# A change to a kernel

A Trainium2 kernel in Tile. Each change is traced through the code before it is run; then its result is given, and at the end why.

## The inputs

From the reference program:

~~~python
D_MODEL = 1024
BATCH = 1
SEQ = 128
DEPTH = 2
DEC_BATCH = 1
DEC_SEQ = 1024
PAST_LEN = 128
GRID_W = 64
N_ATT = (DEPTH + 1) // 2
N_CONV = DEPTH // 2
H_DIFF = 4
DH_DIFF = 64
DIFF_QK = H_DIFF * 2 * DH_DIFF
DIFF_V = H_DIFF * 2 * DH_DIFF
H_MLA = 8
Q_LORA = 256
KV_LORA = 128
QK_NOPE = 64
QK_ROPE = 32
V_MLA = 64
ATT_IN = 2 * DIFF_QK + DIFF_V + Q_LORA + KV_LORA + QK_ROPE
ATT_SPLITS = [DIFF_QK, 2 * DIFF_QK, 2 * DIFF_QK + DIFF_V, 2 * DIFF_QK + DIFF_V + Q_LORA,
              2 * DIFF_QK + DIFF_V + Q_LORA + KV_LORA]
ATT_OUT = DIFF_V + H_MLA * V_MLA
CONV_CH = 512
CONV_WIDTH = 31
POOL_CH = 512
POOL_WINDOWS = (2, 4, 8, 16)
POOL_GROUPS = len(POOL_WINDOWS)
POOL_GC = POOL_CH // POOL_GROUPS
CONV_IN = 2 * CONV_CH + POOL_CH
CONV_OUT = CONV_CH + POOL_CH
D_FF = 4 * D_MODEL
ROPE_BASE = 10000.0
Q_BLOCK = 128
NORM_EPS = 1e-5
DEEPNORM_ALPHA = (2 * DEPTH) ** 0.25
DEEPNORM_BETA = (8 * DEPTH) ** -0.25
kernel_name = 'hybrid_diffattn_mla_conformer_pool_dit'
~~~

The reference program's inputs, by name, type and shape:

~~~text
x_prompt: float32 [1, 128, 1024]
x_sample: float32 [1, 1024, 1024]
cache_diff_k: float32 [1, 1, 128, 4, 128]
cache_diff_v: float32 [1, 1, 128, 4, 128]
cache_mla_ckv: float32 [1, 1, 128, 128]
cache_mla_krope: float32 [1, 1, 128, 32]
c: float32 [1, 1024]
c_ctx: float32 [1024]
w_ada: float32 [2, 1024, 6144]
b_ada: float32 [2, 6144]
ln_mix_g: float32 [2, 1024]
ln_mix_b: float32 [2, 1024]
ln_mlp_g: float32 [2, 1024]
ln_mlp_b: float32 [2, 1024]
w_mlp_in: float32 [2, 1024, 4096]
w_mlp_out: float32 [2, 4096, 1024]
w_att_in: float32 [1, 1024, 1952]
w_uq: float32 [1, 256, 768]
w_ukv: float32 [1, 128, 1024]
q_norm_g: float32 [1, 256]
kv_norm_g: float32 [1, 128]
lam_q1: float32 [1, 64]
lam_k1: float32 [1, 64]
lam_q2: float32 [1, 64]
lam_k2: float32 [1, 64]
diff_norm_g: float32 [1, 128]
w_att_out: float32 [1, 1024, 1024]
w_conv_in: float32 [1, 1024, 1536]
conv_w: float32 [1, 31, 512]
conv_b: float32 [1, 512]
conv_norm_g: float32 [1, 512]
conv_norm_b: float32 [1, 512]
w_pool: float32 [1, 4, 128, 128]
pool_scale: float32 [1, 512]
w_conv_out: float32 [1, 1024, 1024]
~~~

## The kernel

This version passes the check below. Parts that the changes do not touch are left out, as marked.

~~~python
import math
from contextlib import ExitStack, contextmanager
import numpy as np
import concourse.bass as bass
import concourse.tile as tile
from concourse import mybir
from concourse.masks import make_identity
from concourse._compat import with_exitstack
F32 = mybir.dt.float32
F32R = mybir.dt.float32r
AF = mybir.ActivationFunctionType
ALU = mybir.AluOpType
# ... lines 13 to 28 left out
CW = 31
PADL = 15
POOLW = (2, 4, 8, 16)
def rope_table():
# ... lines 33 to 38 left out
    for half in (16, 8):
        r, c = ang(row, half).astype(np.float64), ang(col, half).astype(np.float64)
        outs.append(np.concatenate([np.cos(r), np.cos(r), np.cos(c), np.cos(c)], 1))
        outs.append(np.concatenate([-np.sin(r), np.sin(r), -np.sin(c), np.sin(c)], 1))
    return np.concatenate(outs, 1).astype(np.float32)
def pool_table():
    out = np.zeros((4, 4, 8), np.float32)
    for g, w in enumerate(POOLW):
        for e, (n, t0) in enumerate(((SEQ_S, 0), (SEQ_S, SEQ_S - 8), (P, 0), (P, P - 8))):
            t = np.arange(t0, t0 + 8)
            lo = np.maximum(t - w // 2, 0)
# ... lines 50 to 56 stand in the diff
    PE, ACT, DVE, POOL, SP = nc.tensor, nc.scalar, nc.vector, nc.gpsimd, nc.sync
    ST = {"a": ACT, "p": POOL, "s": SP}[CFG["st"]]
    LD = {"a": ACT, "p": POOL, "s": SP}[CFG["ld"]]
    dbg = dbg or {}
    def hi(eng, out, src):
        if eng == "a":
            ACT.copy(out, src)
        elif eng == "p":
            POOL.tensor_scalar(out, src, 1.0, 0.0, op0=ALU.mult, op1=ALU.add)
        else:
            DVE.tensor_copy(out, src)
    def lo(eng, out, src, h):
# ... lines 69 to 76 left out
    class Pipe:
        def __init__(self):
            self.gens = []
        def add(self, g, skip=0):
            if next(g, self) is not self:
                self.gens.append([g, skip])
        def step(self):
            left = []
            for it in self.gens:
# ... lines 86 to 89 left out
                left.append(it)
# ... lines 91 to 94 left out
    def run_all(g):
        for _ in g:
            pass
    class Order:
# ... lines 99 to 101 left out
        def __init__(self, bufs, rings={}):
# ... lines 103 to 110 left out
        def has(self, op):
            for b in op["take"]:
                if b in self.free:
                    if self.free[b] < op["take"].count(b):
                        return False
                else:
                    _, r, ids, _ = self.slots(b)
# ... lines 118 to 120 left out
        def take(self, op):
            for b in op["take"]:
# ... lines 123 to 135 left out
        def add(self, eng, ns, fn, deps=(), take=(), give=(), prio=None):
            op = dict(eng=eng, ns=ns, fn=fn, need=[d for d in deps if d is not None], take=take, give=give,
                      prio=(len(self.ops) if prio is None else prio, len(self.ops)), end=None)
            self.ops.append(op)
            return op
        def ready(self, op):
# ... lines 142 to 144 left out
        def emit(self, spare=None):
            todo = {}
            for op in sorted(self.ops, key=lambda p: p["prio"]):
                todo.setdefault(op["eng"], []).append(op)
            until = {e: 0 for e in todo}
            now, done, left = 0, [], len(self.ops)
            while left:
# ... lines 152 to 156 left out
                for e, ops in todo.items():
                    if until[e] > now:
                        later.append(until[e])
                        continue
                    for op in ops[: self.AHEAD]:
                        at = self.ready(op)
                        if at is None:
                            continue
                        if at > now:
                            later.append(at)
                            continue
                        if any(b in short for b in op["take"]) or not self.has(op):
                            short.update(op["take"])
# ... lines 170 to 177 left out
                    self.take(op)
                    op["end"] = until[e] = now + op["ns"]
                    done.append(op)
                    later.append(op["end"])
                    op["fn"]()
                if spare:
                    later.append(now + 100)
# ... lines 185 to 193 left out
    big = ctx.enter_context(tc.tile_pool(name="big", bufs=6))
    rawp = ctx.enter_context(tc.tile_pool(name="rawp", bufs=2))
    def raw_tile(name):
        return rawp.tile([P, 1024], F32, tag="raw", name=name)
    def phase(es, side):
        def mk(nm, b, **k):
            if "space" not in k:
                k["side"] = side
            return es.enter_context(tc.tile_pool(name=nm, bufs=b, reuse_waits="tile", **k))
        return mk
    wcount = [0]
    def load_w(src, pool, mid=None, engs=("a", "v"), name="w", keep=None, kept=None):
        n = wcount[0]
        wcount[0] += 1
        raw = raw_tile(f"raw{n}")
# ... lines 209 to 211 left out
        hi(engs[0], w[:, 0], raw)
        if kept is not None:
            SP.dma_start(out=w[:, 1].bitcast(F32), in_=kept)
        else:
            lo(engs[1], w[:, 1], raw, w[:, 0])
# ... lines 217 to 281 left out
        DVE.tensor_tensor(out=lpr, in0=lq[:, 0::2, :], in1=lq[:, 1::2, :], op=ALU.mult)
        ls = sp.tile([P, 2], F32, name="ls")
        DVE.tensor_reduce(out=ls, in_=lpr, axis=AX.X, op=ALU.add)
        le = sp.tile([P, 2], F32, name="le")
        ACT.activation(le, ls, AF.Exp)
        DVE.tensor_tensor(out=lam, in0=le[:, 0:1], in1=le[:, 1:2], op=ALU.subtract)
        DVE.tensor_scalar(lam, lam, float(LAM_INIT), None, op0=ALU.add)
# ... lines 289 to 292 left out
    def ada(l, s, h, sp, psm, pst, engs, raws=None, rb=3, ab_=1, between=None):
        c0 = s * D + h * 512
        def raw_half(name):
            return raws.tile([P, 1024], F32, tag="raw", bufs=rb, name=name) if raws else raw_tile(name)
# ... lines 297 to 302 left out
        for k2 in range(4):
# ... lines 304 to 308 left out
            for _ in range(CFG["bt"]) if between else ():
# ... lines 310 to 332 left out
        for c in range(2) if off_pe else ():
            parts = raw_half(f"ap{l}{s}{h}{c}").rearrange("p (i n) -> p i n", i=2).bitcast(F32R)
            hi("a", parts[:, 0], acc[:, c])
            lo(CFG["qe"][2], parts[:, 1], acc[:, c], parts[:, 0])
            for i in range(2):
                PE.matmul(ps[:2, :], pick[:, c, :], parts[:, i], start=c == 0 and i == 0 and not on_pe, stop=c == 1 and i == 1)
        am = sp.tile([P, 512], F32, tag="am", bufs=ab_, name=f"am{l}{s}{h}")[:2]
        hi(CFG["qe"][3], am, ps[:2, :])
# ... lines 341 to 348 left out
        DVE.tensor_tensor(out=mt[:, :, 4 * h : 4 * h + 4], in0=pt[:, :8].rearrange("p (k c) -> p c k", k=4), in1=b, op=ALU.add)
# ... lines 350 to 355 left out
    ab = {}
    def make_ab(key, l, s_sh, s_sc, ln):
        A = const.tile([P, 2, KD], F32, name=f"A{key}")
        B = const.tile([P, 2, KD], F32, name=f"B{key}")
        DVE.tensor_scalar(A, mods[l, s_sc], 1.0, None, op0=ALU.add)
# ... lines 361 to 368 left out
        ab[key] = (A, B)
    def make_xm(key, n, src, tmp, pst, engs=("p", "v"), xb=3):
        A, B = ab[key]
        xh = big.tile([P, KD, 384], F32R, tag="big", name=f"xh_{key}{n}")
        xl = big.tile([P, KD, 384], F32R, tag="big", name=f"xl_{key}{n}")
        segs = [(0, 384, 0)] if n < 2 else [(0, 256, 0), (256, 384, 1)]
        for k in range(KD):
# ... lines 376 to 378 left out
            t = tmp.tile([P, 384], F32, tag="xt", bufs=xb, name=f"xm_{key}{n}{k}")
            for s0, s1, c in segs:
                ACT.activation(t[:, s0:s1], ps[:, s0:s1], AF.Identity, scale=A[:, c, k : k + 1], bias=B[:, c, k : k + 1])
            hi(engs[0], xh[:, k, :], t)
            lo(engs[1], xl[:, k, :], t, xh[:, k, :])
# ... lines 384 to 388 left out
        st = sp.tile([P, 2, 6], F32, tag="bst", name=f"bst{i}")
# ... lines 390 to 431 left out
        DVE.tensor_tensor(out=t1, in0=src, in1=cos, op=ALU.mult)
# ... lines 433 to 439 left out
    def load_section(wpl, c0, n, raws=None, engs=("a", "v")):
        out = []
        for k2 in range(4):
            i = wcount[0]
            wcount[0] += 1
            raw = raws.tile([P, 1024], F32, tag="raw", bufs=8, name=f"raw{i}") if raws else raw_tile(f"raw{i}")
            rv = raw.rearrange("p (m n) -> p m n", m=2)[:, :, :n]
            SP.dma_start(out=rv, in_=a["w_att_in"][0][k2 * 256 : (k2 + 1) * 256, c0 : c0 + n].rearrange("(m p) n -> p m n", p=P))
            for m in range(2):
                w = wpl.tile([P, 2, 512], F32R, tag="w", name=f"wa{i}{m}")
                hi(engs[0], w[:, 0, :n], rv[:, m])
                lo(engs[1], w[:, 1, :n], rv[:, m], w[:, 0, :n])
                out.append(w)
        return out
    def att_in_phase(x, es, wpl, ws):
        with es:
# ... lines 456 to 460 left out
            late = phase(first, "left")("ai_late", 1)
# ... lines 462 to 471 left out
            wuq = late.tile([P, 2, 2, 768], F32R, name="wuq")
            for k in range(2):
                raw = tmp.tile([P, 1024], F32, tag="qs", name=f"rawuq{k}")
                SP.dma_start(out=raw[:, :768], in_=a["w_uq"][0, k * P : (k + 1) * P, :])
                hi("a", wuq[:, 0, k, :], raw[:, :768])
                lo("v", wuq[:, 1, k, :], raw[:, :768], wuq[:, 0, k, :])
            wkv = late.tile([P, 2, 2, 512], F32R, name="wkv")
# ... lines 479 to 491 left out
            def mla_v(t, slot):
                c0 = {**{i: i * P for i in range(NS)}, "ctx": SEQ_S, "prompt": TOK}[slot]
                ps = psu.tile([P, 512], F32, tag="mm", name=f"mv{slot}")
                mm3(ps, [ckvT[:, i, c0 : c0 + P] for i in range(2)], [wkv[:, i, 1, :] for i in range(2)], True, True)
                if slot == "prompt":
                    vmp = tmp.tile([P, 512], F32, tag="stg", bufs=CFG["stg"], name="vmp")
# ... lines 498 to 511 left out
            ck = tmp.tile([P, 512], F32, tag="stg", bufs=CFG["stg"], name="ck")
            SP.dma_start(out=ck, in_=a["cache_diff_k"][0, 0].rearrange("t h d -> t (h d)"))
            cv = tmp.tile([P, 512], F32, tag="stg", bufs=CFG["stg"], name="cv")
# ... lines 515 to 521 left out
            kc = tmp.tile([P, 512], F32, tag="stg", bufs=CFG["stg"], name="kc")
# ... lines 523 to 537 left out
            kpp = late.tile([P, P], F32, name="kpp")
            def project(ws, t, n, name):
                ps = (psu if name == "sec_q" and t % 2 else psm).tile([P, 512], F32, tag="mm", name=f"{name}{t}")
# ... lines 541 to 543 left out
            def sec_a(t, ps):
# ... lines 545 to 590 left out
                for hf in range(2):
                    pq = psu.tile([P, 512], F32, tag="mm", name=f"uq{t}{hf}")
                    for k in range(2):
                        mm3(pq[:, :384], [cq[:, i, k * P : (k + 1) * P] for i in range(2)],
                            [wuq[:, i, k, hf * 384 : (hf + 1) * 384] for i in range(2)], k == 0, k == 1)
                    ACT.activation(qs[:, hf * 4 : hf * 4 + 4, 0:96], pq[:, :384].rearrange("p (h e) -> p h e", h=4), AF.Copy, scale=-(96 ** -0.5))
# ... lines 597 to 602 left out
                for hf in range(2):
                    pq = pst.tile([P, 512], F32, tag="t", name=f"qmt{t}{hf}")
# ... lines 605 to 612 left out
                        st = tmp.tile([P, 512], F32, tag="stg", bufs=CFG["stg"], name=f"qmp{hf}")
# ... lines 614 to 634 left out
                    so = tmp.tile([P, 4, P], F32, tag="stg", bufs=CFG["stg"], name=f"{nm}o{t}{g}")
# ... lines 636 to 651 left out
                    kp = tmp.tile([P, 512], F32, tag="stg", bufs=CFG["stg"], name="kprm")
# ... lines 653 to 660 left out
                so = tmp.tile([P, 512], F32, tag="stg", bufs=CFG["stg"], name=f"pro{slot}")
                DVE.tensor_copy(so, pt)
                ST.dma_start(out=pd_d[:, slot, :], in_=so)
            def sec_v(t, ps):
# ... lines 665 to 668 left out
                else:
                    vp = tmp.tile([P, 512], F32, tag="stg", bufs=CFG["stg"], name="vprm")
# ... lines 671 to 674 left out
            def sec_q(t, ps):
                qv = qx.tile([P, 512], F32, tag="qraw", name=f"qraw{t}")
                ACT.activation(qv, ps, AF.Copy, scale=-0.125)
                if t < NS:
                    rq = tmp.tile([P, 8, 64], F32, tag="rop", name=f"rq{t}")
# ... lines 680 to 696 left out
                    ps = psu.tile([P, 512], F32, tag="mm", name=f"mk{pair}{n}")
# ... lines 698 to 702 left out
                ps = psu.tile([P, 512], F32, tag="mm", name=f"mkp{pair}")
# ... lines 704 to 712 left out
            qx = pool("ai_qx", CFG["qx"])
# ... lines 714 to 723 left out
    def attention_phase():
        ot = [[big.tile([P, KD, 384], F32R, tag="big", name=f"o{part}{n}") for part in range(2)] for n in range(3)]
        with ExitStack() as es:
# ... lines 727 to 730 left out
            vp = pool("at_v", 2)
# ... lines 732 to 736 left out
            def o_parts(k, rows, tok0, n, eh, el, f32src):
                done = 0
                while done < n:
                    c, off = divmod(tok0 + done, 384)
                    m = min(n - done, 384 - off)
                    oh, ol = ot[c][0][rows, k, off : off + m], ot[c][1][rows, k, off : off + m]
# ... lines 743 to 837 left out
            class PromptDiff(Prompt):
# ... lines 839 to 849 left out
                def plan(self, od, pr, after):
# ... lines 851 to 854 left out
                    def out():
                        self.ou = ep.tile([P, TOK], F32, tag="e", name="pdou")[:, :512]
                        DVE.tensor_copy(self.ou, self.po)
                    def parts(f):
                        for h in range(HD):
                            o_parts(h, slice(0, P), SEQ_S, P, "a" if f else None, None if f else "v", self.ou[:, h * P : (h + 1) * P])
# ... lines 861 to 882 left out
                        def out(g=g):
                            self.f = sp.tile([P, 2, P], F32, tag="pmv", bufs=1, name=f"pmv{g}")
                            for j in range(2):
                                ACT.copy(self.f[64 * j : 64 * j + 64], self.po[:64].rearrange("p (a j n) -> p j a n", a=2, j=2)[:, j])
# ... lines 887 to 891 left out
            class Unit:
# ... lines 893 to 904 left out
                def plan_tr(self, od, pr, ready, av_ns):
# ... lines 906 to 916 left out
                    if self.j:
                        for g in range(3):
                            a = od.add("pe", av_ns[g], lambda g=g: self.av(g), self.pair.ends if g == 0 else [a],
                                       take=("t",) if g == 0 else (), give=("pt", "pt"), prio=pr + pri["AV"] + g)
# ... lines 921 to 942 left out
            class DiffUnit(Unit):
# ... lines 944 to 950 left out
                def plan(self, od, n):
# ... lines 952 to 960 left out
                    if self.j:
                        o = od.add("a", 330, self.out, [self.last_av], give=("t",), prio=pr + self.pri["O"])
                        self.pair.head.outs.append(o)
                        if self.pr == 3:
                            hd = self.pair.head
                            w = DiffNorm(lambda: hd.ou, SEQ_S, self.h, lambda: hd.sums).plan(od, hd.outs, pr + self.pri["N"])
                            od.add("p", 4600, lambda: o_put(self.h, slice(0, P), 0, None, SEQ_S, ("p", "p"), hd.ou), [w], prio=pr + self.pri["N"] + 205)
# ... lines 968 to 998 left out
                def out(self):
                    pr, hd = self.pr, self.pair.head
                    ACT.copy(hd.ou[:, pr * 256 : (pr + 1) * 256], self.pair.po[:, :256])
            class MlaUnit(Unit):
                pri = CFG["mpri"]
                lo_pool = CFG["mlp"]
# ... lines 1005 to 1008 left out
                def plan(self, od, n):
                    pr = 100 * n
                    sc = []
                    for c in range(3):
                        sc.append(od.add("pe", 519, lambda c=c: self.score(c), sc[-1:], take=("s",) if c == 0 else (), prio=pr + self.pri["S"] + c))
                    self.scored = sc[-1]
                    mx = od.add("v", 1350, self.maxes, sc, prio=pr + self.pri["MX"])
                    ex = od.add("a", 1420, self.exps, [mx], take=("e",), give=("s",), prio=pr + self.pri["EX"])
                    self.plan_tr(od, pr, ex, (710, 710, 710))
                    if self.j:
                        hd = self.pair.head
                        o = od.add("a", 370, self.out0, [self.last_av], prio=pr + self.pri["O"])
                        hd.outs.append(od.add("v", 430, self.out1, [o], give=("t",), prio=pr + self.pri["O"] + 1))
                        if self.pr == 3:
                            hd.norm_plan(od, pr + self.pri["N"])
# ... lines 1024 to 1050 left out
            class Head:
# ... lines 1052 to 1067 left out
                def norm_plan(self, od, pr):
                    w = od.add("v", 170, self.recips, self.outs, prio=pr)
                    w = od.add("v", 1300, self.diag, [w], take=("e",), prio=pr + 1)
                    for c in range(2):
                        b = od.add("pe", 870, lambda c=c: self.spread(c), [w], take=("t",), give=("e",) if c else (), prio=pr + 2 + c)
# ... lines 1073 to 1078 left out
            def load_head(i):
                hd = heads[i]
                hd.sums = sp.tile([P, 8], F32, tag="sums", bufs=3, name=f"sums{i}")
                if i < HD:
# ... lines 1083 to 1090 left out
                    hd.v = vp.tile([P, NK, 2, P], F32R, tag="v", name=f"v{h}")
                    SP.dma_start(out=hd.v.bitcast(F32), in_=vd_d[:, h])
                    hd.ou = raw_tile(f"ou{h}")
                else:
# ... lines 1095 to 1102 left out
                    if h % 2 == 0:
                        vt[0] = vp.tile([P, 2, NK, 2, 64], F32R, tag="v", name=f"vm{h}")
# ... lines 1105 to 1108 left out
            for i in range(HD + HM):
                for pr in range(4):
# ... lines 1111 to 1113 left out
                    pairs.append(p)
# ... lines 1115 to 1136 left out
            for prompt, n in zip((PromptDiff(), PromptMla()), CFG["pn"]):
# ... lines 1138 to 1140 left out
            with tc.manual_schedule(engines={mybir.EngineType.PE, mybir.EngineType.Activation, mybir.EngineType.DVE, mybir.EngineType.Pool}):
                od.emit()
        return ot
    def out_phase(l, ot, w_name, x_first, key, before=None):
        with ExitStack() as es:
# ... lines 1146 to 1151 left out
            def load(wpl, k):
                w[k] = load_w(a[w_name][0, k * P : (k + 1) * P, :], wpl, engs=("a", CFG["wo"][ks.index(k)]), name="wo")
            def product(t):
                pp = psm if l == 0 or t % 3 < 2 else psx
                pss = [pp.tile([P, 512], F32, tag="mm", name=f"op{l}{t}{h}") for h in range(2)]
# ... lines 1157 to 1161 left out
            if l == 0:
# ... lines 1163 to 1168 left out
                for i, k in enumerate(ks):
                    load(wp if i < 4 else wpl, k)
# ... lines 1171 to 1189 left out
            def tail(t, pss):
# ... lines 1191 to 1203 left out
                norm_tile(r, sp, f"o{l}{t}", on_act=CFG["op_act"])
                ST.dma_start(out=xres_d[t], in_=r)
                rs[t] = r
                if t % 3 == 2:
                    yield
                    x.append(make_xm(key, t // 3, rs, tmp, pst, engs=CFG["op_xm"], xb=CFG["oxb"]))
            for t in range(NT):
                pss = first[t] if t in first else product(t)
                if l == 0 and t in CFG["oa"]:
                    pipe.add(ada(0, 5, CFG["oa"].index(t), adp, (psa, "t"), (psa, "t"), CFG["ae"][3], adp), CFG["al"])
# ... lines 1214 to 1217 left out
    def mlp_phase(l, x, key, uy=None, cvs=None):
        last = l == 1
        NCH = FF // 256
        LAG = CFG["lag"] if uy else NCH
        with ExitStack() as es:
# ... lines 1223 to 1226 left out
            hp = pool("ml_h", 1)
# ... lines 1228 to 1238 left out
            for i in range(4):
                hp.tile([P, 2, 2, 384], F32R, tag=f"h{3 - i if l else i}", name=f"h{l}_{i}")
            turn = [0]
            def next_pool():
                turn[0] += 1
                return wl if turn[0] % 3 == 1 else wp
# ... lines 1245 to 1256 left out
            def m1(c, n, w):
                ht = hp.tile([P, 2, 2, 384], F32R, tag=f"h{hcount[0] % 4}", name=f"h{l}{c}{n}")
                hcount[0] += 1
                for m in range(2):
                    ps = ps1.tile([P, 512], F32, tag="mm", name=f"m1{l}{c}{n}{m}")
                    for k in range(KD):
                        wt = w[k // 4]
                        cols = slice((k % 4) * 256 + m * P, (k % 4) * 256 + (m + 1) * P)
                        mm3(ps[:, :384], [wt[:, i, cols] for i in range(2)], [x[n][i][:, k, :] for i in range(2)], k == 0, k == KD - 1)
# ... lines 1266 to 1271 left out
            RQ = CFG["rq"][l]
            def m2(c, t, hw, gs=None, quarters=None):
# ... lines 1274 to 1276 left out
                for h in range(2):
                    hs = slice(h * 512, (h + 1) * 512)
                    ps = ps2.tile([P, 512], F32, tag="mm", name=f"m2{l}{c}{t}{h}")
# ... lines 1280 to 1292 left out
            for n in range(3):
                with prio(CFG["m1_prio"][n]):
# ... lines 1295 to 1319 left out
            def finish(t, lt):
                dst = (o["y_sample"][0, t * P : (t + 1) * P, :] if t < NS else o["y_prompt"][0]) if last else xres_d[t]
                if last and t in CFG["fin_v"]:
# ... lines 1323 to 1330 left out
                if last:
                    (POOL if t < CFG["fin_pool"] else DVE).tensor_tensor(out=y[t], in0=y[t], in1=lt[:, 0, :], op=ALU.mult)
                    POOL.tensor_tensor(out=y[t], in0=y[t], in1=lt[:, 1, :], op=ALU.add)
                ST.dma_start(out=dst, in_=y[t])
            adas = [(*ls, h) for ls in (((1, 5),) if last else ((1, 0), (1, 1), (1, 2), (1, 3), (1, 4))) for h in range(2)]
# ... lines 1336 to 1344 left out
            for c in range(NCH - 1):
                if adas:
                    pipe.add(ada(*adas.pop(0), adp, (pst, "t"), (pst, "t"), CFG["ae"][2]))
                elif c == RQ and not last:
# ... lines 1349 to 1360 left out
                if end:
                    w2n = load2(c + 1)
                    if last:
                        tl = big.tile([P, 3, D], F32, tag="big", name="tail")
# ... lines 1365 to 1370 left out
                for n in range(3 if c < LAG else 2):
# ... lines 1372 to 1376 left out
                    if end:
                        hw.append((hts.pop((c + 1, n)), w2n))
                    if end and n == 2:
                        prompt_residual(xr8)
                    for t in CFG["eo"] if end and n == 2 else range(3 * n, 3 * n + 3):
# ... lines 1382 to 1386 left out
                    if end:
# ... lines 1388 to 1391 left out
                        if gp is None and not uy:
                            gp = hp.tile([P, 1536], F32, tag=f"h{3 * (c + 1) % 4}", name="gp")[:, :D]
                            load_bc(gp, gate_d[l, 5][1])
                        if not last:
                            x_next.append(make_xm(key, n, y, tmp, pst, engs=CFG["xm_engs"] if n < 2 else CFG["xm_last"]))
# ... lines 1397 to 1401 left out
            for c in range(LAG, NCH, 2):
# ... lines 1403 to 1406 left out
                for _ in range(CFG["ci"][(c - LAG) // 2]):
# ... lines 1408 to 1420 left out
                if end:
                    gp = hp.tile([P, 1536], F32, tag=f"h{hcount[0] % 4}", name="gp")[:, :D]
                    load_bc(gp, gate_d[l, 5][1])
                    prompt_residual(load_xr8())
                for t in CFG["eo"] if end else range(6, NT):
# ... lines 1426 to 1428 left out
            x_next.append(make_xm(key, 2, y, tmp, pst, engs=CFG["xm_last"]))
# ... lines 1430 to 1437 left out
    def conv_begin(cvs, i, x, w, psp, tmp, uy):
# ... lines 1439 to 1442 left out
        for n in range(2):
            pss = []
            for e in range(2):
                ps = psp.tile([P, 512], F32, tag="mm", name=f"ci{i}{n}{e}")
                for k in range(KD):
                    mm3(ps[:, :384], [w[e][:, h, k * P : (k + 1) * P] for h in range(2)], [x[n][h][:, k, :] for h in range(2)], k == 0, k == KD - 1)
                pss.append(ps)
                if e == 0:
                    sg = tmp.tile([P, 384], F32, tag="xt", bufs=3, name=f"csg{i}{n}")
                    ACT.activation(sg, ps[:, :384], AF.Sigmoid)
            for c0, m, d0 in pieces(n, PADL):
                DVE.tensor_tensor(out=u[:, d0 : d0 + m], in0=pss[1][:, c0 : c0 + m], in1=sg[:, c0 : c0 + m], op=ALU.mult)
        with prio(CFG["tapp"]):
            for j in range(CFG["tt"][i]):
# ... lines 1457 to 1464 left out
    def conv_phase(x, cvs, uyes):
# ... lines 1466 to 1472 left out
        if CFG["cvo"]:
            cp = pool("cv_c", 2)
        if not CFG["cvo"]:
# ... lines 1476 to 1485 left out
        Order.CHAIN = CFG["chain"]
        od = Order({}, {"raw": 2, "w": 4, "mm": 4, "sg": 3, "tap": 3, "cn": 3, "k": 2, "wdg": 2, "l": 2})
        def load(src, mid, lo_eng, pri, name):
            box = {}
            def dma():
                box["raw"] = raw = raw_tile(f"raw{name}")
                SP.dma_start(out=raw.rearrange("p (m n) -> p m n", m=mid), in_=src)
                box["w"] = wp.tile([P, 2, 1024], F32R, tag="w", name=name)
            w = d = box["op"] = od.add("sp", 2500, dma, take=("raw", "w"), prio=pri)
            w = od.add("a", 1050, lambda: hi("a", box["w"][:, 0], box["raw"]), [w], prio=pri)
            w = od.add(lo_eng, 1130 if lo_eng == "v" else 2300, lambda: lo(lo_eng, box["w"][:, 1], box["raw"], box["w"][:, 0]), [w], give=(("raw", d),), prio=pri)
            return box, w
        def proj(box, n, nm, ready, pri, give=()):
            def fn():
                box[nm, n] = ps = psm.tile([P, 512], F32, tag="mm", name=f"cv{nm}{n}")
                w = box["w"]
                for k in range(KD):
                    mm3(ps[:, :384], [w[:, i, k * P : (k + 1) * P] for i in range(2)], [x[n][i][:, k, :] for i in range(2)], k == 0, k == KD - 1)
            return od.add("pe", 3850, fn, ready + late[n], take=("mm",), give=give, prio=pri)
        late = [[], [], [od.add("x", CFG["late"], lambda: None)]]
        dgs, zs, gated, wrs, win, done, tabs = {}, {}, {}, {}, {}, {}, {}
        last = [None] * 3
        def conv_in(i, pri):
            (bg, rg), (ba, ra) = [load(W[:, c * P : (c + 1) * P].rearrange("(k p) n -> p k n", p=P), KD, CFG["clo"][2 * i + e], pri, f"wc{c}")
                                  for e, c in enumerate((4 + i, i))]
            for n in (2,):
                g = proj(bg, n, f"g{i}", [rg, ra], pri, (("w", bg["op"]),) if n == 2 else ())
                q = proj(ba, n, f"a{i}", [rg, ra], pri, (("w", ba["op"]),) if n == 2 else ())
                box = {}
                def sig(n=n, box=box):
                    box["sg"] = sp.tile([P, 384], F32, tag="sg", bufs=3, name=f"sg{i}{n}")
                    ACT.activation(box["sg"], bg[f"g{i}", n][:, :384], AF.Sigmoid)
                def mul(n=n, box=box):
                    for c0, m, d0 in pieces(n, PADL):
                        DVE.tensor_tensor(out=cvs["u", i][:, d0 : d0 + m], in0=ba[f"a{i}", n][:, c0 : c0 + m], in1=box["sg"][:, c0 : c0 + m], op=ALU.mult)
                s = od.add("a", 500, sig, [g], take=("sg",), give=(("mm", g),), prio=pri)
                gated[i, n] = od.add("v", 480, mul, [s, q], give=(("mm", q), ("sg", s)), prio=pri)
        never = dict(end=None, eng=None)
        class Taps:
            def __init__(self, i, c0, c1, at, npe):
                self.i, self.c0, self.c1, self.m = i, c0, c1, c1 - c0
                self.need = gated.get((i, min((c1 + PADL - 1) // 384, 2)))
                self.at, self.npe, self.v, self.ends = at or npe, npe, None, []
                self.first = od.add("y", 1, lambda: None, [never])
                self.through = od.add("y", 1, lambda: None, [never])
                for n, (b0, b1) in enumerate(CH):
                    if c0 < b1 and b0 < c1:
                        done.setdefault((i, n), []).append(self.through)
            def step(self, now, last):
# ... lines 1535 to 1537 left out
                op = dict(eng="v", ns=225 + self.m * 103 // 100, need=[need] if need else [], take=(), give=(), prio=None, end=None)
                at = od.ready(op)
                if at is None or at > now and not (last and self.v):
# ... lines 1541 to 1544 left out
                op["fn"] = lambda: conv_tap(cvs, self.i, j, self.c0, self.c1, not self.npe)
# ... lines 1546 to 1552 left out
        def pe_taps(i):
            npe = CFG["npe"][i]
            for n, (c0, c1) in enumerate(PCH[i] if npe else ()):
                box = {}
                def fn(c0=c0, c1=c1, box=box, n=n):
                    box["ps"] = psk.tile([P, 512], F32, tag="k", name=f"tp{i}{n}")[:, : c1 - c0]
                    for j in range(npe):
                        PE.matmul(box["ps"], dgs[i][:, j, :], cvs["u", i][:, j + c0 : j + c1], start=j == 0, stop=j == npe - 1)
                p = od.add("pe", npe * (c1 - c0) * 168 // 100, fn, [gated[i, min((c1 + PADL - 1) // 384, 2)], diags[i]], take=("k",),
                           give=(("wdg", diags[i]),) if n == len(PCH[i]) - 1 else (), prio=CFG["ppri"][i])
                over = [u for u in units if u.i == i and u.c0 < c1 and c0 < u.c1]
                def merge(c0=c0, c1=c1, box=box):
                    acc = cvs["acc", i][:, c0:c1]
                    DVE.scalar_tensor_tensor(out=acc, in0=box["ps"], scalar=vec("conv_b", i), in1=acc, op0=ALU.add, op1=ALU.add)
                m = od.add("v", 225 + (c1 - c0) * 103 // 100, merge, [p] + [u.first for u in over], give=(("k", p),), prio=-1)
                for u in over:
                    u.ends.append(m)
        units, diags = [], {}
        def diag(i):
            npe = CFG["npe"][i]
            def fn():
                dgs[i] = sp.tile([P, max(CFG["npe"]), P], F32, tag="wdg", bufs=2, name=f"wdg{i}")
                for j in range(npe):
                    ACT.activation(dgs[i][:, j, :], ident, AF.Copy, scale=convw[:, i, j : j + 1])
            if npe:
                diags[i] = od.add("a", 280 * npe, fn, take=("wdg",), prio=500 + i)
        def spare(e, now):
            if e == "v":
                live = [u for u in units if u.at < CW][: CFG["live"]]
                for force in (False, True):
                    for u in live:
# ... lines 1584 to 1586 left out
        def pool_in(gs, pri):
            zin = {g: [] for g in gs}
            ws = {g: load(W[:, (8 + g) * P : (9 + g) * P].rearrange("(k p) n -> p k n", p=P), KD, CFG["clo"][8 + g], pri, f"wz{g}") for g in gs}
            st = {}
            for g in gs:
                def start(g=g):
                    z = zs[g] = zp.tile([P, ZL], F32, tag="z", name=f"z{g}")
                    for c0, c1 in ((0, HB), (ZP, ZP + HB), (ZL - HB, ZL)):
                        POOL.memset(z[:, c0:c1], 0.0)
                st[g] = od.add("p", 150, start, [ws[g][1]], prio=pri)
            for n in range(3):
                for g in gs:
                    box, r = ws[g]
                    last[n] = q = proj(box, n, f"z{g}", [r], pri, (("w", box["op"]),) if n == 2 else ())
                    def out(g=g, n=n, box=box):
                        for c0, m, d0 in pieces(n, HB):
                            ACT.copy(zs[g][:, d0 : d0 + m], box[f"z{g}", n][:, c0 : c0 + m])
                    zin[g].append(od.add("a", 500, out, [q, st[g]], give=(("mm", q),), prio=pri))
            for g in gs:
                windows(g, zin[g], pri + CFG["wpri"])
        def windows(g, ready, pri):
            w, box = POOLW[g], {}
            e = CFG["we"][g]
            steps = w.bit_length() - 1
            def adds():
                s, ln = zs[g], ZL
# ... lines 1613 to 1617 left out
                box["s"] = s
            t = win[g, "adds"] = od.add(e, (2620 if e == "p" else 1300) * steps, adds, ready, take=(("tap", steps),), prio=pri)
            b0 = HB - w // 2
            def mean():
                s, z = box["s"], zs[g]
                for e, c0 in enumerate((0, SEQ_S - HB, SEQ_S + HB, ZN - HB)):
                    k = b0 + c0
                    DVE.tensor_tensor(out=s[:, k : k + HB], in0=s[:, k : k + HB], in1=tabs["pcnt"][:, g, e], op=ALU.mult)
                DVE.scalar_tensor_tensor(out=z[:, HB : HB + ZN], in0=s[:, b0 : b0 + ZN], scalar=1.0 / w, in1=z[:, HB : HB + ZN],
                                         op0=ALU.mult, op1=ALU.subtract)
            win[g] = od.add("v", 1700, mean, [t, tabs["op"]], give=(("tap", t),), prio=pri)
        oc = {}
        def parts(n):
            if n not in oc:
                oc[n] = [big.tile([P, KD, 384], F32R, tag="big", name=f"oc{part}{n}") for part in range(2)]
            return oc[n]
        def pool_out(g, n, pri):
            box = {}
            sc = vec("pool_scale", g)
            def fn():
                m = 384 if n < 2 else ZN - 768
                box["ps"] = psl.tile([P, 512], F32, tag="t", name=f"wp{g}{n}")
                PE.matmul(box["ps"][:, :m], wrs[g], zs[g][:, HB + n * 384 : HB + n * 384 + m], start=True, stop=True)
            def out(part):
                for c0, d0, q in [(0, 0, 384)] if n < 2 else [(0, 0, 256), (256 + HB, 256, 128)]:
                    oh, ol = [t[:, 4 + g, d0 : d0 + q] for t in parts(n)]
                    ps = box["ps"][:, c0 : c0 + q]
                    if part == 0:
                        ACT.activation(oh, ps, AF.Copy, scale=sc)
                    else:
                        DVE.scalar_tensor_tensor(out=ol, in0=ps, scalar=sc, in1=oh.bitcast(F32), op0=ALU.mult, op1=ALU.subtract)
            t = od.add("pe", 700, fn, [win[g], tabs["op"]], take=("l",), prio=pri)
            w = od.add("a", 500, lambda: out(0), [t, last[n]], prio=pri)
            od.add("v", 530, lambda: out(1), [w], give=(("l", t),), prio=pri)
        def norm(n, pri):
            xn, ready = {}, []
            need = [op for i in range(4) for op in done.get((i, n), ())] + [done.get(n - 1)]
            for j in range(3):
                t = 3 * n + j
                b = {}
                def tr(t=t, b=b):
                    c0 = t * P if t < NS else SEQ_S + PADL
                    b["ps"] = ps = psk.tile([P, 512], F32, tag="k", name=f"ct{t}")
                    for i in range(4):
                        PE.transpose(ps[:, i * P : (i + 1) * P], cvs["acc", i][:, c0 : c0 + P], ident)
# ... lines 1663 to 1673 left out
                def out(t=t, j=j, b=b):
                    xn[j] = cp.tile([P, 512], F32, tag="cn", bufs=3, name=f"cn{t}")
                    ACT.activation(xn[j], b["ps"], AF.Identity, scale=b["rs"][:, :1], bias=b["rs"][:, 1:2])
                p = od.add("pe", 450, tr, need, take=("k",), prio=pri)
                w = od.add("v", 760, stats, [p], prio=pri)
                w = od.add("p", 470, root, [w], prio=pri)
                w = od.add("v", 80, shift, [w], prio=pri)
                ready.append(od.add("a", 670, out, [w], take=("cn",), give=(("k", p),), prio=pri))
            for i in range(4):
                b = {}
                def back(i=i, b=b):
                    b["ps"] = ps = psl.tile([P, 512], F32, tag="t", name=f"cb{n}{i}")
                    for j in range(3):
                        PE.transpose(ps[:, j * P : (j + 1) * P], xn[j][:, i * P : (i + 1) * P], ident)
                def silu(i=i, b=b):
                    b["t"] = sp.tile([P, 384], F32, tag="sg", bufs=3, name=f"cs{n}{i}")
                    ACT.activation(b["t"], b["ps"][:, :384], AF.Silu, scale=vec("conv_norm_g", i), bias=vec("conv_norm_b", i))
                p = done[n] = od.add("pe", 340, back, ready, take=("l",), give=[("cn", r) for r in ready] if i == 3 else (), prio=pri)
                s = od.add("a", 560, silu, [p, last[n]], take=("sg",), give=(("l", p),), prio=pri)
                oh = CFG["ohi"]
                w = od.add(oh, 560, lambda i=i, b=b: hi(oh, parts(n)[0][:, i, :], b["t"]), [s, last[n]], prio=pri)
                od.add("v", 470, lambda i=i, b=b: lo("v", parts(n)[1][:, i, :], b["t"], parts(n)[0][:, i, :]), [w], give=(("sg", s),), prio=pri)
        def small():
            tabs["pcnt"] = sp.tile([P, 4, 4, HB], F32, tag="pcnt", bufs=1, name="pcnt")
            load_bc(tabs["pcnt"], a["pcnt"])
            for g in range(4):
                wrs[g] = sp.tile([P, P], F32, tag="wpr", bufs=4, name=f"wpr{g}")
                SP.dma_start(out=wrs[g], in_=a["w_pool"][0, g])
        tabs["op"] = od.add("sp", 2000, small, prio=250)
        for n, w in enumerate(CFG["cord"]):
            if isinstance(w, int):
                conv_in(w, 100 * n)
                diag(w)
            else:
                pool_in([int(c) for c in w], 100 * n)
        units += [Taps(i, 0, UA, CFG["tt"][i], 0) for i in range(4) if CFG["tt"][i] < CW] + [Taps(i, UA, UN, 0, CFG["npe"][i]) for i in CFG["tseq"]]
        for i in range(4):
            pe_taps(i)
        for n in range(3):
            norm(n, CFG["npri"])
            for g in (int(c) for w in CFG["cord"] if isinstance(w, str) for c in w):
                pool_out(g, n, CFG["npri"])
        wo = {}
        for k in (4, 5, 6, 7):
            box, _ = load(a["w_conv_out"][0, k * P : (k + 1) * P, :], 1, CFG["wolo"], CFG["wopri"], f"wo1{k}")
            wo[k] = box
        with tc.manual_schedule(engines={getattr(mybir.EngineType, e) for e in CFG["cman"]}):
# ... lines 1721 to 1725 left out
        return [oc[n] for n in range(3)], ({k: b["w"] for k, b in wo.items()}, psl, outer, close)
    es_in = ExitStack()
    wpl = phase(es_in, "left")("ai_w", CFG["wp"])
    with ExitStack() as es:
        pool = phase(es, "right")
        xp = pool("s0x", CFG["xb"])
# ... lines 1732 to 1734 left out
        with tc.manual_schedule(engines={mybir.EngineType.SP}):
            with ExitStack() as es2:
# ... lines 1737 to 1742 left out
                for s_ in range(2):
                    for h_ in range(2):
                        run_all(ada(0, s_, h_, ap_, (psm, "mm"), (pst, "t"), CFG["ae"][0], raws, 8, between=small))
                run_all(small)
                make_ab("a0", 0, 0, 1, None)
# ... lines 1748 to 1753 left out
                x[2] = make_xm("a0", 2, xs, tmp, pst, xb=2)
                ws = load_section(wpl, 1536, 416, raws, CFG["sa"])
                load_x(0)
            x[0] = make_xm("a0", 0, xs, tmp, pst, xb=2)
            load_x(1)
            x[1] = make_xm("a0", 1, xs, tmp, pst, xb=2)
    att_in_phase(x, es_in, wpl, ws)
    ot = attention_phase()
    wp = ctx.enter_context(tc.tile_pool(name="wp", bufs=4, side="right", reuse_waits="tile"))
# ... lines 1763 to 1766 left out
    oc, before = conv_phase(x, cvs, uyes)
    with ExitStack() as es:
        if CFG["spo"]:
            es.enter_context(tc.manual_schedule(engines={mybir.EngineType.SP}))
        x = out_phase(1, oc, "w_conv_out", False, "f1", before)
# ... lines 1772 to 1778 left out
def kernel(**inputs):
# ... lines 1780 to 1798 left out
    return tuple(r.results[0][f"out_{n}"] for n, _ in _OUTS)
~~~

## The check

Each version is built for the chip and then run in the instruction-level simulator with its race detector on. The run must end, and the outputs must be finite and agree with the reference within bounds. A version can fail by a data race, a semaphore race, a deadlock, NaN or inf, wrong values, a read of memory that it has not written, or a refusal by the build. The simulator fills memory that was never written with NaN and refuses most reads of bytes that still belong to an earlier tile. Tile gives a tile its slot at its first write; tiles of one tag take their slots in the order in which the code first writes them, while other ready work may be reordered; a deadlock over slots is found when the kernel is built.

## Change 1, to the kernel above

~~~diff
--- before.py
+++ after.py
@@ -50,7 +50,7 @@
             hi = np.minimum(t + w // 2 - 1, n - 1)
             out[g, e] = w / (hi - lo + 1).astype(np.float32)
     return out
-CFG = {'fin_v': (6, 7), 'eo': (8, 6, 7), 'xm_last': ('p', 'v'), 'cvo': 0, 'spo': 0, 'wt': 0, 'wopri': 2000, 'wolo': 'v', 'mk': (2, 3, 4, 5), 'al': 1, 'ab': 2, 'hp': (0, 2, 5, 7, 10, 12), 'oa': (2, 5), 'bt': 2, 'xb': 6, 'qe': 'aapa', 'wp': 10, 'sa': ('p', 'v'), 'ae': ('vvvvtttttttttttt', 'v', 'vp', 'va'), 'pn': (46, 62), 'dpri': {'AV': 279, 'TF': -71, 'T': 79, 'CB': 324, 'O': -91, 'RC': 21, 'EX': 285, 'MX': 29, 'LO': 71, 'HI': 12, 'S': -214, 'N': -247, 'NO': 34}, 'dlp': (0, 1, 2), 'mpri': {'AV': 298, 'TF': -153, 'T': -2, 'CB': 63, 'O': 155, 'RC': -35, 'EX': 194, 'MX': 108, 'LO': 298, 'HI': -84, 'S': -403, 'N': 48, 'NO': -214}, 'mlp': (), 'qx': 2, 'a0': 1, 'stg': 3, 'wa': 4, 'st': 'a', 'ld': 's', 'sp_prio': 0, 'm1_prio': (0, 0, 0), 'rq': (10, 10), 'wo': 'vvvvvvvv', 'op_act': True, 'op_xm': ('a', 'v'), 'fin_pool': 9, 'xm_engs': ('p', 'v'), 'lo': 'ppp', 'nd': (21, 21, 20, 16), 'npe': (8, 8, 8, 8), 'cord': ('32', 0, 1, 2, 3, '10'), 'tpri': 1000, 'npri': 0, 'wpri': 0, 'cpri': 0, 'we': 'pppp', 'oxb': 2, 'tseq': (0, 1, 2, 3), 'lag': 6, 'ci': (2, 1, 1, 0, 0), 'tt': (31, 31, 31, 31), 'tapp': 40, 'live': 4, 'pq': 2, 'sth': 6, 'chain': 60, 'ohi': 'a', 'ppri': (110, 210, 310, 410), 'late': 25000, 'clo': 'vvvvvvvvvvvv', 'cman': ('Activation', 'DVE', 'Pool'), 'tch': (((0, 369), (369, 1167)), ((0, 1167),), ((0, 1167),), ((0, 384), (384, 768), (768, 1167)))}
+CFG = {'fin_v': (6, 7), 'eo': (8, 6, 7), 'xm_last': ('p', 'v'), 'cvo': 0, 'spo': 0, 'wt': 0, 'wopri': 2000, 'wolo': 'v', 'mk': (2, 3, 4, 5), 'al': 1, 'ab': 2, 'hp': (0, 2, 5, 7, 10, 12), 'oa': (2, 5), 'bt': 2, 'xb': 6, 'qe': 'aapa', 'wp': 10, 'sa': ('p', 'v'), 'ae': ('vvvvtttttttttttt', 'v', 'vp', 'va'), 'pn': (46, 62), 'dpri': {'AV': 279, 'TF': -71, 'T': 79, 'CB': 324, 'O': -91, 'RC': 21, 'EX': 285, 'MX': 29, 'LO': 71, 'HI': 12, 'S': -214, 'N': -247, 'NO': 34}, 'dlp': (0, 1, 2), 'mpri': {'AV': 298, 'TF': -153, 'T': -2, 'CB': 63, 'O': 155, 'RC': -35, 'EX': 194, 'MX': 108, 'LO': 298, 'HI': -84, 'S': -403, 'N': 48, 'NO': -214}, 'mlp': (), 'qx': 2, 'a0': 1, 'stg': 3, 'wa': 4, 'st': 'a', 'ld': 's', 'sp_prio': 0, 'm1_prio': (0, 0, 0), 'rq': (10, 10), 'wo': 'vvvvvvvv', 'op_act': True, 'op_xm': ('a', 'v'), 'fin_pool': 9, 'xm_engs': ('p', 'v'), 'lo': 'ppp', 'nd': (21, 21, 20, 16), 'npe': (8, 8, 8, 8), 'cord': ('32', 0, '10', 1, 2, 3), 'tpri': 1000, 'npri': 0, 'wpri': 0, 'cpri': 0, 'we': 'pppp', 'oxb': 2, 'tseq': (0, 1, 2, 3), 'lag': 6, 'ci': (2, 1, 1, 0, 0), 'tt': (31, 31, 31, 31), 'tapp': 40, 'live': 4, 'pq': 2, 'sth': 6, 'chain': 60, 'ohi': 'a', 'ppri': (110, 210, 310, 410), 'late': 25000, 'clo': 'vvvvvvvvvvvv', 'cman': ('Activation', 'DVE', 'Pool'), 'tch': (((0, 369), (369, 1167)), ((0, 1167),), ((0, 1167),), ((0, 384), (384, 768), (768, 1167)))}
 @with_exitstack
 def trunk(ctx: ExitStack, tc: tile.TileContext, a: dict, o: dict, dbg=None):
     nc = tc.nc
~~~

### Trace

1. The diff has one hunk, the `CFG` line. Only `'cord'` differs: `('32', 0, 1, 2, 3, '10')` becomes `('32', 0, '10', 1, 2, 3)`. It sets the creation order and `100 * n` priorities of `conv_in` and `pool_in`. Touched through them are, among others, the rings raw (2), w (4), mm (4), l (2), the array `last`, and the `big` tag (6 slots). Shapes and tags do not change.

2. New priorities: `pool_in([3,2])` 0, `conv_in(0)` 100, `pool_in([1,0])` 200, `conv_in(1)` 300, `conv_in(2)` 400, `conv_in(3)` 500. Formerly `pool_in([1,0])` had 500 and was the last projection group. The string filter in `for g in (int(c) for w in CFG["cord"] if isinstance(w, str) ...)` still yields 3, 2, 1, 0, so `pool_out` keeps its order.

3. Are names still defined before use? `gated`, `diags` and `win` are filled by the whole `cord` loop before `units`, `pe_taps`, `norm` and `pool_out`. This closes. Space is unchanged as well, since no tile is added or resized.

4. What does `last[n]` guard? `last[n] = q = proj(...)` is written only in `pool_in`, so it ends as z0's projection of chunk n. Its users are `w = od.add("a", 500, lambda: out(0), [t, last[n]])` and the silu/hi ops. Of these, `out(0)` and the hi ops call `parts(n)`, which makes `big.tile(..., tag="big")` twice. Six `big` slots hold x[0], x[1], x[2], hi and lo. So `last[n]` stands for "every read of x[n] has been issued".

5. Is that still true for n = 0 and 1? `conv_in` runs `for n in (2,)` only; chunks 0 and 1 are read there by nobody else. z0 comes last among the z projections, so oc[0] and oc[1] are safe.

6. For n = 2: `conv_in(1)`, `(2)` and `(3)` each project `x[2]` twice, now at priorities 300 to 500, behind z0's projection at 200. Nothing links `out(0)` for n = 2 to them. Question: can the emission still place them first?

7. Walk the w ring of 4. z3 and z2 take two, conv 0 takes two. `late[2]` holds every n = 2 projection until 25000 ns, and weights are given back only at n = 2. z1 and z0 reuse z3's and z2's slots, conv 1 reuses conv 0's, conv 2 reuses z1's and z0's, conv 3 reuses conv 1's. Conv 2's second weight is given by z0's n = 2 projection, which is `last[2]` itself; its DMA, `hi` and `lo` then take 2500 + 1050 + 1130 ns. Conv 3's weights come later still.

8. Is `pool_out(3, 2)` ready by then? z3's n = 2 projection ends near 29 µs, the four adds take 10480 ns and `mean` 1700, so `win[3]` is near 43 to 46 µs. The z1/z0 weights load near 34 µs, and six projections of 3850 ns bring `last[2]` near 57 µs. `pool_out(3,0)` and `(3,1)` pass when `last[0]` and `last[1]` end, so oc[0] and oc[1] take the slots of x[0] and x[1] first. `pool_out(3,2)` then holds an l slot and its ACT op runs at `last[2]`, priority 0.

9. Could the `AHEAD` window hide it? Its value is left out. The prio-0 PE ops of norm and pool_out number 33, and norm needs the taps of all convs for chunks 1 and 2. The passing kernel must reach conv 0's projection at priority 100 behind most of them, since only two l slots exist before `last[0]`. `pool_out(3,2)` stands at position 30 at most, inside such a window.

10. Consequence: ACT's emitted order has the first write of oc[2] before `hi("a", box["w"][:, 0], box["raw"])` of conv 3. `cman` includes `Activation`, so ACT keeps that order. The oc[2] write needs x[2]'s slot, free only after all its accessors, conv 3's projection included. That projection needs conv 3's `hi` on ACT, which stands behind the oc[2] write. The cycle is closed.

11. Might another `big` slot serve oc[2]? The tag has 6; oc[0] and oc[1] fill four, which `out_phase` reads only later, and x[2] keeps two. None is left. Slots are waited for rather than overwritten, so neither a race nor stale data comes first.

12. Weighing: the other places close, and the cycle rests on priorities and rings with a margin of several microseconds. The forecast is a slot deadlock found at build, because `last[2]` no longer covers the last readers of x[2].

Verdict before the run: it deadlocks (chance of passing: 6 in 100).

### Result

The version deadlocked.

~~~text
DeadlockException: Deadlock detected!
Tile rawwc3_18906 (needed by I-18907, InstDMACopy from kernel.py::1492) is waiting for a slot of tag 'raw' of pool 'rawp' (bufs=2); all of that tag's slots are held by rawwc2_18808, rawwc7_18865.
Tile oc02_18819 (needed by I-18821, InstActivation from kernel.py::1646) is waiting for a slot of tag 'big' of pool 'big' (bufs=6); all of that tag's slots are held by oc00_18669, oc01_18775, oc10_18670, oc11_18776, xh_a12_18082, xl_a12_18083.
Tile wp10_18868 (needed by I-18869, InstMatmult from kernel.py::1640) is waiting for a slot of tag 't' of pool 'cv_psl' (bufs=2); all of that tag's slots are held by wp22_18815, wp32_18811.
If the tiles on a line above must be live at the same time, raise bufs= for their tag or give some of them another tag.
  line 1796, in kernel: with _tile.TileContext(nc, schedule_with_timeline_sim=True) as tc:
~~~

## Trying a fix

Step 10 found this cycle. Tile oc02 waits for a big slot while xh_a12 and xl_a12 hold two; rawwc3, conv 3's second weight, waits behind rawwc2 and rawwc7. The repair must make last[2] include conv_in's reads, keeping the new cord.

~~~diff
--- before.py
+++ after.py
@@ -1511,5 +1511,5 @@
             for n in (2,):
                 g = proj(bg, n, f"g{i}", [rg, ra], pri, (("w", bg["op"]),) if n == 2 else ())
-                q = proj(ba, n, f"a{i}", [rg, ra], pri, (("w", ba["op"]),) if n == 2 else ())
+                last[n] = q = proj(ba, n, f"a{i}", [rg, ra], pri, (("w", ba["op"]),) if n == 2 else ())
                 box = {}
                 def sig(n=n, box=box):
~~~

norm and pool_out are created after the cord loop, so last[2] becomes conv 3's second projection, at the lowest projection priority. The oc[2] writes then follow every read of x[2]; chunks 0 and 1 keep z0. No projection needs l, k or cn, so pool_out holding both l slots blocks none of them. The left-out ring code might still let an earlier conv fall behind or expose another slot wait, but weights load in priority order, which makes that unlikely. Chance of passing: 88 in 100.

The patched version passed the check.

The run confirms that the writes of oc[2] now come after the reads of `x[2]`; it does not show on a chip, where the patched version was not run. The patch cures the fault and keeps the new `cord`, but those writes again wait for conv 3. The chunk 2 projections of z0, conv 1 and conv 2 are covered only through emission order. That weights load in priority order rests on left-out lines. Collecting each projection in `proj` would be sturdier.

## Why change 1 failed

The first write of a tile that takes over a slot has to follow every reader of the tile that holds it. An operation that stands for those readers must therefore come no earlier than the last of them. The rule follows from the slot discipline in the kernel's check and from the six slots of `big`. Before the change, `pool_in([1, 0])` came last in `cord` at priority 500, so z0's projection followed every conv projection, though no line demanded it. After the change the first write of oc[2] waited only for z0's projection, and in ACT's kept order it came before a `hi` on which a later read of `x[2]` depends.

On a chip. The build stops while the instructions are being ordered, so no program exists and nothing reaches a chip.

The trace in hindsight. Steps 4, 6 and 10 decided it. Step 8's time for `last[2]` is too early: conv 0's two n = 2 projections, at priority 100 and also released at 25000 ns, run before those of z1 and z0, so by the step's own costs it is near 63 µs or later rather than 57. That only leaves `pool_out(3, 2)` more time to be ready, so the conclusion stands.

Recounted: 33 PE operations (21 of `norm`, 12 of `pool_out`), position 30 for `pool_out(3, 2)`, and 4 x 2620 = 10480 all hold. Step 9 rested on the left-out `AHEAD`, and step 8 on estimated times; the message confirms the outcome, though not the times or the window size. Step 9 checked only PE's queue; ACT has 45 such operations, with that write at 42. Step 10 named conv 3's `hi` alone, while the message also shows a raw tile of conv 2 still held. The patched version bears out the missing order, since one changed assignment to `last[n]` was enough to pass.

To carry over. When a change reorders work in a hand-ordered schedule, check each variable that keeps only the last operation of one group: it must still follow every reader, from all groups, of the tile whose slot the next tile takes.
